# A change to a kernel

A Trainium2 kernel in raw Bass. Each change is traced through the code before it is run; then its result is given, and at the end why.

## The inputs

From the reference program:

~~~python
D_MODEL = 1024
BATCH = 1
SEQ = 512
DEPTH = 1
CHUNK = 64
D_MIX = D_MODEL
GDN_HEADS = 4
GDN_HEAD_DIM = 128
GDN_WIDTH = GDN_HEADS * GDN_HEAD_DIM
SC_WIDTH = D_MIX - GDN_WIDTH
SC_GROUPS = 8
GDN_CONV = 4
SC_CONV = 3
D_FF = -(-8 * D_MODEL // (3 * 256)) * 256
RMS_EPS = 1e-6
L2_EPS = 1e-6
Q_OFF = 0
K_OFF = GDN_WIDTH
V_OFF = 2 * GDN_WIDTH
Z_OFF = 3 * GDN_WIDTH
A_OFF = 4 * GDN_WIDTH
BETA_OFF = A_OFF + GDN_HEADS
SCB_OFF = BETA_OFF + GDN_HEADS
SCC_OFF = SCB_OFF + SC_WIDTH
SCH_OFF = SCC_OFF + SC_WIDTH
D_IN = SCH_OFF + SC_WIDTH
N_META = 16
BLOCK = 128
META_PAD = BLOCK - N_META
HEAD_DIM = 64
SB_HEADS = (D_MODEL // 2) // HEAD_DIM
RWKV_HEADS = (D_MODEL // 2) // HEAD_DIM
SB_WIDTH = SB_HEADS * HEAD_DIM
RWKV_WIDTH = RWKV_HEADS * HEAD_DIM
MIX_WIDTH = SB_WIDTH + RWKV_WIDTH
D_FF_2 = 2816
W_LORA = 32
A_LORA = 32
G_LORA = 96
N_RWKV_COLS = 3 * RWKV_WIDTH + W_LORA + A_LORA + G_LORA
IN_COLS = 3 * SB_WIDTH + N_RWKV_COLS
LNX_EPS = 64e-5
def setup_inputs(seed=0):
    out = dict(first_inputs(seed))
    for name, value in second_inputs(seed + 1).items():
        if name != "x":
            out[name + "_2"] = value
    return out
def setup_inputs(seed=0):
    import zlib
    import numpy as np
    out = dict(_drawn_inputs(seed))
    spreads = {}
    factors = {'norm1_w': 4.65,
     'gdn_norm_w': 24.492,
     'norm2_w': 8.0,
     'ffn1_norm_2': 5.991,
     'mix_norm_2': 3.909,
     'rwkv_w_up_2': 4.222,
     'rwkv_k_k_2': 196.776,
     'rwkv_k_a_2': 3.345,
     'rwkv_lnx_w_2': 190.497,
     'rwkv_lnx_b_2': 189.27,
     'ffn2_norm_2': 28.269,
     'final_norm_2': 22.672}
    for name, (base, spread) in spreads.items():
        noise = np.random.default_rng([zlib.crc32(name.encode()), seed]).standard_normal(out[name].shape)
        drawn = base * np.exp(spread * noise) if base else spread * noise
        out[name] = __import__('jax').numpy.asarray(drawn.astype(out[name].dtype))
    for name, factor in factors.items():
        out[name] = (out[name] * factor).astype(out[name].dtype)
    return out
~~~

## The kernel

This version passes the check below. Parts that the changes do not touch are left out, as marked.

~~~python
import concourse.bass as bass
from concourse import mybir
from contextlib import ExitStack
D = 1024
T1 = 512
NM = 16
T2 = T1 + NM
KT = 8
FT = 22
SLAB = 1024
EPS = 1e-6
KAPPA = 0.6065306597126334
PAD = 48
TP = T2 + PAD
NCH = 9
# ... lines 16 to 19 left out
for _n, _k in (("c", 8), ("b_ada", 48), ("norm1", 8), ("convq", 48), ("convs", 12), ("gdn", 1), ("norm2", 8),
               ("normf", 8), ("ffn1", 8), ("mix", 8), ("mu", 14), ("w0", 4), ("a0", 4), ("kk", 4), ("ka", 4),
               ("rk", 4), ("lnw", 4), ("lnb", 4), ("ffn2", 8), ("final", 8), ("alog", 1), ("dtb", 1)):
# ... lines 23 to 32 left out
IN_ORDER = [4, 5, 6, 7, 0, 1, 2, 3] + list(range(8, 28))
ORDER = [("ab", 0, 512, True)]
# ... lines 35 to 39 left out
for _w in ("f0", "f1", "f2"):
    if _w == "f2":
# ... lines 42 to 45 left out
        ORDER += [("w_out2", _i, SLAB, True) for _i in range(8)]
# ... lines 47 to 57 left out
CUTS = list(CUT)
# ... lines 59 to 62 left out
    def at(self, name, turn=0):
        return self.sem, turn * len(self.place) + self.place[name]
    def up(self, name, turn=0):
        self.n += 1
        assert self.at(name, turn)[1] == self.n, (self.sem.name, name, turn)
        return self.sem, 1
# ... lines 69 to 71 left out
    def at(self, item):
        return self.sem, item + 1
    def up(self, item):
        self.n += 1
        assert item + 1 == self.n, (self.sem.name, item)
        return self.sem, 1
def alternate(*streams):
    live = list(streams)
    while live:
# ... lines 81 to 86 stand in the diff
def pipeline(n, prepare, scan):
    ready, scanned = set(), set()
    def preparer(first):
        for i in range(first, n, 2):
            while i >= 2 and i - 2 not in scanned:
                yield
            yield from prepare(i)
            ready.add(i)
    def scanner():
        for i in range(n):
            while i not in ready:
                yield
            yield from scan(i)
            scanned.add(i)
    live = [scanner(), preparer(0), preparer(1)]
    while live:
        for s in list(live):
            if next(s, alternate) is alternate:
                live.remove(s)
            yield
def later_by(n, stream):
    for _ in range(n):
        yield
    yield from stream
def program(nc, xT, metaT, cols, consts, slabs, lup, gup, out):
    f32, f32r = mybir.dt.float32, mybir.dt.float32r
    ALU, ACT = mybir.AluOpType, mybir.ActivationFunctionType
    ve, ae, ge, te, se = nc.vector, nc.scalar, nc.gpsimd, nc.tensor, nc.sync
# ... lines 115 to 121 left out
    def sbuf(name, shape, dt=f32, st=top):
        return st.enter_context(nc.sbuf_tensor(name, shape, dt))
# ... lines 124 to 130 left out
    NR, NS = 4, 3
    X = sbuf("X", [128, KT, T2])
    HH = sbuf("HH", [128, KT, T2], f32r)
    HL = sbuf("HL", [128, KT, T2], f32r)
# ... lines 135 to 150 left out
    XF = X[:, :, :].rearrange("p k t -> p (k t)")
# ... lines 152 to 206 left out
    m2 = ExitStack()
    XSAVE = nc.dram_tensor("xsave", (128, KT * T1), f32, kind="Internal").ap()
    BSAVE = nc.dram_tensor("bsave", (128, 4 * T1), f32, kind="Internal").ap()
    KC[2] = sbuf("KC2", [128, 256], st=m2)
    QA = sbuf("QA", [128, 4, 512], st=m2)
    KA = sbuf("KA", [128, 4, 640], st=m2)
    VT = sbuf("VT", [128, 5, 512], st=m2)
    PM = sbuf("PM", [128, 1], st=m2)
    GUP = sbuf("GUP", [96, 512], st=m2)
    XG = sbuf("XG", [96, T2], st=m2)
    VB = sbuf("VB", [128, 4, 64 + TP], st=m2)
    AR = sbuf("AR", [128, 4, NCH, 2, 64], st=m2)
    BK = sbuf("BK", [128, 4, NCH, 2, 64], st=m2)
    WCC = sbuf("WCC", [128, 4, NCH], st=m2)
    KAM = sbuf("KAM", [128, 4], st=m2)
    m3 = ExitStack()
    LUP = sbuf("LUP", [64, 512], st=m3)
    RES = sbuf("RES", [128, TP], st=m3)
    LX = sbuf("LX", [64, T2], st=m3)
    SG = [sbuf(f"SG{i}", [128, 1 + TP], st=m3) for i in range(2)]
    VS = sbuf("VS", [128, 640], st=m3)
    R1, K1, SW, SA, CS, KK, EX = (XF[:, TP * i:TP * i + TP] for i in range(7))
# ... lines 229 to 233 left out
    ATT = [RAWS[:, 1792 * i:1792 * i + 1792] for i in range(2)]
    MM, SV, BKT = ([XF[:, 2112 * i + o:2112 * i + o + n].rearrange("p (h t) -> p h t", h=8) for i in range(2)]
                   for o, n in ((0, 1024), (1024, 512), (1536, 512)))
    RX = [sbuf(f"RX{i}", [128, 4, 64], st=m4) for i in range(2)]
    rinv = [Inverse(m4, f"rv{i}") for i in range(2)]
    m4.close()
    BON = sbuf("BON", [128, 4, 512], st=m2)
    EPL = sbuf("EPL", [128, 1], st=m2)
    TL = [sbuf(f"TL{i}", [128, 512], st=m2) for i in range(8)]
    m2.close()
    IH.append(sbuf("IHf2", [128, FT, T1], f32r))
    IL.append(sbuf("ILf2", [128, FT, T1], f32r))
    s_in, s_x, s_k0, s_k1, s_k2 = (sem(x) for x in ("s_in", "s_x", "s_k0", "s_k1", "s_k2"))
    s_ad = [sem(f"s_ad{i}") for i in range(8)]
    s_raw = [sem(f"s_raw{i}") for i in range(NR)]
    s_xs, s_bl, s_out = sem("s_xs"), sem("s_bl"), sem("s_out")
# ... lines 250 to 311 left out
    qa, qm = count("qa"), count("qm")
    hp = [steps(f"hp{i}", "z", "c") for i in range(2)]
    ho = [count(f"ho{i}") for i in range(2)]
    ha = [steps(f"ha{i}", "abs", "exp", "ln", "hi", "att") for i in range(2)]
    hs = [count(f"hs{i}") for i in range(2)]
# ... lines 317 to 320 left out
    cat2_hi, cat2_lo = count("cat2_hi"), count("cat2_lo")
    epl = count("epl")
    gn_p = [steps(f"gn_p{i}", "mean", "var", "gate") for i in range(4)]
    gn_d = [steps(f"gn_d{i}", "c", "n", "w", "b", "g") for i in range(4)]
    gn_a = [steps(f"gn_a{i}", "sq", "ln", "exp") for i in range(4)]
    gn_g = count("gn_g")
    gn_hi = count("gn_hi")
# ... lines 328 to 351 left out
    KHI = [HH[:, a:a + 4, :].rearrange("p k t -> p (k t)") for a in (0, 4)]
    KLO = [HL[:, a:a + 4, :].rearrange("p k t -> p (k t)") for a in (0, 4)]
# ... lines 354 to 366 left out
        return n_acc.at(sum(ADDED[x] for x in ADDED if x < q) + k - 1)
# ... lines 368 to 387 left out
    def tensor():
        def slab_gemm(which, j, ps, xh, xl, nk, halves, ready=None, m=128, first=True, last=True, k0=0, order=None):
# ... lines 390 to 392 left out
            for x, k in enumerate(order or range(nk)):
                if x:
                    yield
                if ready is not None:
# ... lines 397 to 422 left out
        def later_sums(n, *norms):
            for _ in range(n):
# ... lines 425 to 647 left out
        def feed_forward(f, q, *sums):
# ... lines 649 to 663 left out
            alternate(*(slab_gemm(name + "gu"[u], 0, free(u), HH, HL, KT, halves, normed(q)) for u in range(2)),
# ... lines 665 to 667 left out
            for job in range(2, 2 * FT):
                if f == 0 and job == 22:
                    ada_column(5, bank(7))
                finish(slab_gemm(name + "gu"[job % 2], job // 2, free(job), HH, HL, KT, halves))
# ... lines 672 to 693 left out
        def projected(which, j, job, ready=None):
            return slab_gemm(which, j, shifted_bank(job), HH, HL, KT, H2, ready)
        alternate(projected("lora", 0, 0, normed(4)), later_sums(6, 4))
# ... lines 697 to 717 left out
        def attention_inputs(i):
            for s in range(3):
                yield from projected("w_in2", 12 + 4 * s + i, 2 + 7 * i + 3 + s)
# ... lines 721 to 728 left out
        for i in range(4):
# ... lines 730 to 734 left out
            alternate(features(i), ai, ai, ai)
        bonus(3)
        def rw_prepare(n):
# ... lines 738 to 763 left out
            yield from invert(rinv[e], UP[e], p, d, a, rg[e], t, A, B)
        def rw_scan(n):
            e, t = n % 2, n // 2
            te.wait_ge(*ra[e].at("v", t))
            if n:
                te.wait_ge(*qd.at("w1", n - 1))
                if n > 1:
                    te.wait_ge(*qm.at(n - 2))
# ... lines 772 to 809 left out
        def heads():
            for i in range(4):
                for x, j in enumerate(BLOCKS):
                    r, n = 5 * i + x, LEN[j]
                    for b in range(2):
                        if x:
                            te.wait_ge(*ha[b].at("att", r - 1))
                        elif i:
                            te.wait_ge(*hs[b].at(i - 1))
                    for b, q in enumerate(HALF):
                        te.matmul(PS[:, b, 0:n], KA[q, i, 128 * j:128 * j + 128], QA[q, i, 512 - n:512], start=True,
                                  stop=True).then_inc(*hp[b].up("z", r))
                    for _ in range(7):
                        yield
                    for b in range(2):
                        te.wait_ge(*hd[b].at("lo", r))
                        for part in (KHI[b], KLO[b]):
                            ins = te.matmul(PS[:, b, 0:n], TRIR[:, :], part[:, KAT[x]:KAT[x] + n], start=False, stop=True,
                                            skip_group_check=True)
                        if x:
                            if x > 1:
                                te.wait_ge(*hl.at(6 * i + 2 * x - 4 + b))
                            m = LEN[j + 1]
                            for part in (KHI[b], KLO[b]):
                                ins = te.matmul(PS[:, b, n - m:n], ONER[:, :], part[:, 512:512 + m], start=False,
                                                stop=True, skip_group_check=True)
                        ins.then_inc(*hp[b].up("c", r))
                    for _ in range(3):
                        yield
                for b in range(2):
                    te.wait_ge(*ha[b].at("att", 5 * i + 4))
                    te.wait_ge(*hg[b].at("emask", 4 * i + 3))
                for j in range(5):
                    for b, q in enumerate(HALF):
                        h = 2 * i + b
                        ins = te.matmul(PS[q, b, 512 - LEN[j]:512], VT[:, j, 64 * h:64 * h + 64],
                                        ATT[b][:, OFF[j]:OFF[j] + LEN[j]], start=(j == 0), stop=(j == 4))
                        if j == 4:
                            ins.then_inc(*ho[b].up(i))
                yield
# ... lines 850 to 859 stand in the diff
            te.matmul(A, con("bones"), AR[:, i, 1:NCH, 1, :], start=True, stop=True).then_inc(*gn_p[i].up("mean"))
            yield
            yield
            te.wait_ge(*gn_a[i].at("sq"))
            te.matmul(A, con("bones"), TL[2 * i + 1][:, :], start=True, stop=True).then_inc(*gn_p[i].up("var"))
            yield
            yield
            yield
# ... lines 868 to 884 stand in the diff
                if m < 6:
                    te.wait_ge(*gn_d[m - 2].at("g"))
                else:
                    te.wait_ge(*wo2_x.at(m - 6))
                finish(slab_gemm("w_out2", m, bank(m % 6), HH, HL, KT, H1, joined2))
# ... lines 890 to 892 left out
    def vector():
# ... lines 894 to 913 left out
        def apply_norm(q, wcols, shift, t0):
# ... lines 915 to 917 left out
            def low(k):
                ve.wait_ge(*n_hi.at(z + k))
                ve.scalar_tensor_tensor(HL[:, k, t0:T2], TMP[k % 3][:, 0:n], shift[:, k:k + 1],
                                        HH[:, k, t0:T2].bitcast(f32), ALU.add,
                                        ALU.subtract).then_inc(*n_lo.up(z + k))
            for k in range(KT):
                if k >= 3:
                    ve.wait_ge(*n_lo.at(z + k - 3))
                ve.scalar_tensor_tensor(TMP[k % 3][:, 0:n], X[:, k, t0:T2], wcols[:, k:k + 1], RSTD[:, 0:n], ALU.mult,
# ... lines 927 to 929 left out
            low(KT - 1)
        def lower_folded(q, k, t0):
            z = 8 * NORMED[q]
            ve.wait_ge(*n_hi.at(z + k))
            ve.scalar_tensor_tensor(HL[:, k, t0:T2], X[:, k, t0:T2], folded(q, k), HH[:, k, t0:T2].bitcast(f32), ALU.mult,
                                    ALU.subtract).then_inc(*n_lo.up(z + k))
        def meta_tokens():
            mv = SQT[:, 0:256].rearrange("p (a k t) -> p a k t", a=2, k=KT)
            w = CV[:, COLS["ffn1"]:COLS["ffn1"] + 8]
            ve.tensor_tensor(WFN[:, :], CV[:, COLS["normf"]:COLS["normf"] + 8], w, ALU.mult).then_inc(*n_two.up("wfn"))
            ve.tensor_tensor(mv[:, 0], X[:, :, 0:NM], w.unsqueeze(2).broadcast_to([128, KT, NM]),
                             ALU.mult).then_inc(*n_two.up("x"))
        def meta_lower():
            mv = SQT[:, 0:256].rearrange("p (a k t) -> p a k t", a=2, k=KT)
            ve.wait_ge(*n_mh.at("hi"))
            ve.tensor_tensor(HL[:, :, 0:NM], mv[:, 0], HH[:, :, 0:NM].bitcast(f32), ALU.subtract).then_inc(*n_two.up("lo"))
            ve.wait_ge(*n_mh.at("sq"))
            ve.tensor_reduce(SQB[:, 0:NM], SQT[:, 128:256].rearrange("p (k t) -> p t k", k=KT), mybir.AxisListType.X,
# ... lines 948 to 1015 left out
        def project_rest():
            for i in range(10, 28):
                j = IN_ORDER[i]
                for _ in range(7):
# ... lines 1020 to 1053 left out
            for u in range(4):
                ve.wait_ge(*cat1_hi.at(u))
                ve.tensor_tensor(HL[:, 4 + u, NM:T2], YS[:, u, :], HH[:, 4 + u, NM:T2].bitcast(f32),
                                 ALU.subtract).then_inc(*cat1_lo.up(u))
# ... lines 1058 to 1100 left out
        def prepare(b):
# ... lines 1102 to 1113 left out
            for c, q in enumerate(HALF):
                ve.tensor_tensor(DC[e][q, :, :], g4[q, :, c, :], COLT[q, b, 0:4].unsqueeze(2).broadcast_to([64, 4, 64]),
                                 ALU.subtract).then_inc(*d.up(f"dc{c}", t))
# ... lines 1117 to 1126 left out
            for c, q in enumerate(HALF):
                ve.tensor_tensor(KDC[e][q, :], GL[e][q, c, :], COLT[q, b, 0:4],
                                 ALU.subtract).then_inc(*d.up(f"kd{c}", t))
# ... lines 1130 to 1136 left out
            ve.tensor_tensor(AT[e][:, :, :], h4(B[:, 0:256]), dv, ALU.mult).then_inc(*d.up("at", t))
# ... lines 1138 to 1150 left out
        def scan(b):
            e, t = b % 2, b // 2
            for c, q in enumerate(HALF):
# ... lines 1154 to 1158 left out
                ve.tensor_tensor(VN[q, :, :], VBT[e][q, :, :], h4(PS[q, 6, :]), ALU.subtract).then_inc(*sd.up("vn", n))
# ... lines 1160 to 1175 left out
        def lower_gated(i):
            ve.wait_ge(*gt_hi.at(i))
            ve.tensor_tensor(HL[:, 0:4, NM:T2][:, :, PARTS[i]], OG[:, 0:4, PARTS[i]],
                             HH[:, 0:4, NM:T2][:, :, PARTS[i]].bitcast(f32), ALU.subtract).then_inc(*gt_lo.up(i))
# ... lines 1180 to 1190 left out
        def feed_forward(f):
# ... lines 1192 to 1198 left out
            for j in range(FT):
# ... lines 1200 to 1209 left out
                if f:
# ... lines 1211 to 1214 left out
                    if f == 1 and 4 <= j < 12:
                        k = j - 4
                        ve.wait_ge(*n_rs.at("r2"))
                        ve.scalar_tensor_tensor(X[:, k, NM:T2], X[:, k, NM:T2], col("normf", k), L1R[:, 0:T1], ALU.mult,
# ... lines 1219 to 1227 left out
                ve.tensor_tensor(IL[f][:, j, :], t, IH[f][:, j, :].bitcast(f32),
                                 ALU.subtract).then_inc(*ff_lo.up(FT * f + j))
            for m in range(8):
                xv = two(X[:, m, 0:n]) if f == 1 else X[:, m, t0:T2]
# ... lines 1232 to 1240 left out
        def shifted(which, j, job, place, dst, mucol, rows):
# ... lines 1242 to 1246 left out
            ve.tensor_tensor(dst[0:rows], s[0:rows, 0:TP], s[0:rows, 1:1 + TP], ALU.subtract).then_inc(*sh.up("diff", job))
# ... lines 1248 to 1253 left out
        def attention_inputs(i):
            g, r = 2 + 7 * i, two(RSTD[:, :])
            for s in range(3):
                for _ in range(7):
# ... lines 1258 to 1273 left out
        def features(i):
# ... lines 1275 to 1285 left out
            ve.tensor_tensor(SW, CS, SW, ALU.subtract).then_inc(*fd.up("dcs", i))
# ... lines 1287 to 1313 left out
            ve.scalar_tensor_tensor(K1[:, 64:TP], R1[:, 64:TP], col("rk", i), K1[:, 64:TP], ALU.mult,
# ... lines 1315 to 1321 left out
        for i in range(4):
# ... lines 1323 to 1329 left out
            alternate(features(i), ai, ai, ai)
            bonus(i)
        def rw_prepare(n):
# ... lines 1333 to 1352 left out
            yield from invert(rinv[e], UP[e], p, d, a, t, A, B, RX[e][:, :, :],
                              lambda: n >= 2 and ve.wait_ge(*qp.at("x", n - 2)))
        def rw_scan(n):
# ... lines 1356 to 1374 left out
        def heads():
            for i in range(4):
                for x, j in enumerate(BLOCKS):
                    r, n = 5 * i + x, LEN[j]
                    for _ in range(4):
                        yield
                    for b in range(2):
                        t = TT[b][r % 2]
                        ve.wait_ge(*ha[b].at("ln", r))
                        ve.scalar_tensor_tensor(t[:, 0:n], PS[:, b, 0:n], 0.0, t[:, 0:n], ALU.max,
                                                ALU.add).then_inc(*hd[b].up("m", r))
                        if j == 0:
                            ve.wait_ge(*hd[b].at("m", r))
                            ve.wait_ge(*fz.at("pm"))
                            ve.tensor_scalar(t[:, 0:n], t[:, 0:n], PM[:, 0:1], None, ALU.mult).then_inc(*hm[b].up(i))
                    yield
                    if x > 1:
                        for b in range(2):
                            lower_sum(i, x - 1, b)
                    yield
                    for b in range(2):
                        ve.wait_ge(*ha[b].at("hi", r))
                        ve.scalar_tensor_tensor(KLO[b][:, KAT[x]:KAT[x] + n], TT[b][r % 2][:, 0:n], -1.0,
                                                KHI[b][:, KAT[x]:KAT[x] + n].bitcast(f32), ALU.mult,
                                                ALU.subtract).then_inc(*hd[b].up("lo", r))
                    for _ in range(4):
                        yield
                yield
        def lower_sum(i, x, b):
            n = LEN[BLOCKS[x]]
            ve.wait_ge(*hh.at(6 * i + 2 * x - 2 + b))
            ve.scalar_tensor_tensor(KLO[b][:, 512:512 + n], TT[b][(5 * i + x) % 2][:, 0:n], -1.0,
                                    KHI[b][:, 512:512 + n].bitcast(f32), ALU.mult,
                                    ALU.subtract).then_inc(*hl.up(6 * i + 2 * x - 2 + b))
        def attention_parts():
            for _ in range(ATT_TICKS):
                yield
            for j in range(4):
                yield
                ve.wait_ge(*cat2_hi.at(j))
                ve.tensor_tensor(HL[:, j, NM:T2], QA[:, j, :], HH[:, j, NM:T2].bitcast(f32),
                                 ALU.subtract).then_inc(*cat2_lo.up(j))
# ... lines 1417 to 1424 stand in the diff
            yield
            ve.wait_ge(*gn_p[i].at("mean"))
            ve.scalar_tensor_tensor(ch(t[:, :]), ch(A), -1.0 / 64, AR[:, i, 1:NCH, 1, :], ALU.mult,
                                    ALU.add).then_inc(*d.up("c"))
            yield
            yield
            yield
            ve.wait_ge(*gn_a[i].at("exp"))
            ve.tensor_tensor(t[:, :], t[:, :], s[:, :], ALU.mult).then_inc(*d.up("n"))
            ve.wait_ge(*d.at("n"))
            ve.tensor_scalar(t[:, :], t[:, :], col("lnw", i), col("lnb", i), ALU.mult, ALU.add).then_inc(*d.up("w"))
            ve.wait_ge(*d.at("w"))
            ve.wait_ge(s_bl, 16)
            ve.tensor_tensor(t[:, :], BON[:, i, :], t[:, :], ALU.add).then_inc(*d.up("b"))
            yield
# ... lines 1440 to 1450 stand in the diff
            ve.tensor_tensor(X[:, m, NM:T2], bank(m % 6), X[:, m, NM:T2], ALU.add).then_inc(*wo2_x.up(m))
        for k in range(KT):
            lower_folded(5, k, NM)
        feed_forward(2)
        ve.wait_ge(*n_rs.at("r6"))
        for k in range(5):
            ve.scalar_tensor_tensor(X[:, k, NM:T2], X[:, k, NM:T2], col("final", k), RSTD[:, 0:T1], ALU.mult,
                                    ALU.mult).then_inc(*n_out.up(k))
    def scalar():
        split = [0]
        def split_to(c):
            while split[0] <= min(c, len(CUTS) - 1):
# ... lines 1463 to 1467 left out
                ae.activation(WH[s % NS][:, 0:n], RAW[i % NR][:, 0:n], ACT.Copy).then_inc(*w_hi.up(s))
                split[0] += 1
        def begin(which, j, ahead=2, cap=len(CUTS)):
            split_to(min(CUT[which, j] + ahead, cap))
        def log_and_exp():
            ae.preload_act_table_set("natural_log_exp_and_others")
        def square(q, k, t0):
# ... lines 1475 to 1477 left out
            ae.activation((TMP[k % 3] if k else SQA)[:, 0:n], X[:, k, t0:T2],
                          ACT.Square).then_inc(*n_sq.up(8 * SQUARED[q] + k))
        def square_weighted(k):
            if k >= 3:
                ae.wait_ge(*n_acc2.at(k - 3))
            ae.activation((SQT, RSTD)[k % 2][:, 0:T1] if k else SQB[:, NM:T2], X[:, k, NM:T2], ACT.Square,
# ... lines 1484 to 1504 left out
        def upper_folded(q, k, t0):
            ae.activation(HH[:, k, t0:T2], X[:, k, t0:T2], ACT.Identity,
                          scale=folded(q, k)).then_inc(*n_hi.up(8 * NORMED[q] + k))
        def upper(q, shift, t0):
            z, n = 8 * NORMED[q], T2 - t0
            for k in range(KT):
                ae.wait_ge(*n_h.at(z + k))
                if shift is None:
                    ae.activation(HH[:, k, t0:T2], TMP[k % 3][:, 0:n], ACT.Copy).then_inc(*n_hi.up(z + k))
                else:
                    ae.activation(HH[:, k, t0:T2], TMP[k % 3][:, 0:n], ACT.Identity,
# ... lines 1516 to 1519 left out
        for k in range(KT):
            square(0, k, NM)
        ae.wait_ge(s_k0, 16)
        ae.activation(ONER[:, :], con("ones"), ACT.Copy).then_inc(*c_act.up("ones"))
        rstd(0, T1)
        begin("ab", 0, 1)
        upper(0, MOD[:, 0:8], NM)
        def evict(i):
# ... lines 1528 to 1534 left out
            ae.activation(STG[i % 2][:, 3:515], b, ACT.Copy).then_inc(*cv_ev.up(i))
# ... lines 1536 to 1552 left out
        begin("w_in", IN_ORDER[0], 1)
        for i in range(1, 10):
            begin("w_in", IN_ORDER[i], 1)
# ... lines 1556 to 1568 left out
            if i == 7:
                begin("w_in", IN_ORDER[8], 1)
# ... lines 1571 to 1576 left out
        begin("w_in", IN_ORDER[10], 1)
        evict(9)
        silu(8)
        begin("w_in", IN_ORDER[11], 1)
        l2_roots(4)
        def project_rest():
            for i in range(10, 28):
                j = IN_ORDER[i]
                begin("w_in", j, 1 if i < 24 else 2)
                for _ in range(8):
# ... lines 1587 to 1591 left out
                if i < 16:
                    ae.wait_ge(*gemm.at(CUT["w_in", j]))
                    ae.activation(Z[:, j - 12, :], bank(MAIN_AT["w", j] % 2), ACT.Copy).then_inc(*z_ev.up(j - 12))
# ... lines 1595 to 1597 left out
                elif (j - 16) % 3 == 0:
# ... lines 1599 to 1601 left out
                    ae.activation(YS[:, u, :], bank(MAIN_AT["w", j] % 2), ACT.Copy).then_inc(*sc_ev.up(u))
# ... lines 1603 to 1606 left out
            for u in range(4):
                ae.wait_ge(*sc.at("y", u))
                ae.wait_ge(*gemm.at(CUT["w_in", 27]))
                ae.activation(HH[:, 4 + u, NM:T2], YS[:, u, :], ACT.Copy).then_inc(*cat1_hi.up(u))
                yield
            begin("w_out", 1, 1)
        def invert(w, p, a, t, A, B):
            yield
            ae.wait_ge(*p.at("i2", t))
            ae.activation(w.L2, h4(B[:, 0:256]), ACT.Copy).then_inc(*a.up("l2", t))
            yield
            ae.wait_ge(*p.at("i3", t))
            ae.activation(w.U2, h4(A[:, 0:256]), ACT.Copy).then_inc(*a.up("u2", t))
# ... lines 1620 to 1622 left out
            ae.activation(w.LD, h4(A[:, 0:256]), ACT.Copy).then_inc(*a.up("l4", t))
# ... lines 1624 to 1626 left out
            ae.activation(w.L2, h4(A[:, 0:256]), ACT.Copy).then_inc(*a.up("l8", t))
# ... lines 1628 to 1630 left out
            ae.activation(w.U2, h4(A[:, 0:256]), ACT.Copy).then_inc(*a.up("y", t))
# ... lines 1632 to 1634 left out
            ae.activation(w.L2, h4(A[:, 0:256]), ACT.Copy).then_inc(*a.up("z2", t))
            yield
        def prepare(b):
# ... lines 1638 to 1660 left out
            ae.activation(VBT[e][:, :, :], h4(A), ACT.Copy).then_inc(*a.up("u", t))
            yield
            ae.wait_ge(*p.at("w", t))
            ae.activation(WT[e][:, 0:4, :], h4(B[:, 0:256]), ACT.Copy).then_inc(*a.up("w1", t))
        def scan(b):
            for n in (2 * b, 2 * b + 1):
                yield
                ae.wait_ge(*sp.at("o", n))
                ae.activation(OG[:, 0:4, 64 * n:64 * n + 64], h4(PS[:, 6, 0:256]), ACT.Copy).then_inc(*so.up(n))
# ... lines 1670 to 1681 left out
        def upper_gated(i):
            ae.wait_ge(*gt_y.at("z", (2, 3)[i]))
            ae.wait_ge(*gemm.at(CUT["w_in", 27]))
            ae.activation(HH[:, 0:4, NM:T2][:, :, PARTS[i]], OG[:, 0:4, PARTS[i]], ACT.Copy).then_inc(*gt_hi.up(i))
        pr, dr = project_rest(), later_by(DELTA_TICKS, pipeline(4, prepare, scan))
        alternate(pr, pr, dr, dr, pr, pr, dr, dr, dr)
        for i in range(2):
            upper_gated(i)
        for m in range(8):
            if m:
                begin("w_out", m)
# ... lines 1693 to 1696 left out
        def feed_forward(f, q):
            name, n = FFN[f], T2 if f == 1 else T1
            begin(name + "g", 0)
# ... lines 1700 to 1703 left out
            for j in range(FT):
                if f == 0 and j == 14:
                    ae.wait_ge(*n_two.at("x"))
                    mv = SQT[:, 0:256].rearrange("p (a k t) -> p a k t", a=2, k=KT)
                    ae.activation(HH[:, :, 0:NM], mv[:, 0], ACT.Copy).then_inc(*n_mh.up("hi"))
                    ae.activation(mv[:, 1], X[:, :, 0:NM], ACT.Square).then_inc(*n_mh.up("sq"))
                t = TMP[j % 3][:, 0:n]
                if j:
                    begin(name + "g", j)
                begin(name + "u", j)
# ... lines 1714 to 1723 left out
                ae.activation(IH[f][:, j, :], t, ACT.Copy).then_inc(*ff_hi.up(FT * f + j))
            for m in range(8):
                for t in range(3):
                    begin(name + "d", 3 * m + t)
# ... lines 1728 to 1741 left out
        ae.activation(TRIR[:, :], con("tri"), ACT.Copy).then_inc(*f_tri.up(0))
        begin("lora", 0, 2, last)
# ... lines 1744 to 1746 left out
        ae.activation(LX[32:64, :], R1[32:64, PAD:TP], ACT.Copy).then_inc(*lx.up("copy"))
        begin("lora", 1, 2, last)
# ... lines 1749 to 1781 left out
        def attention_inputs(i):
            for s in range(3):
                begin("w_in2", 12 + 4 * s + i, 2, last)
                for _ in range(7):
# ... lines 1786 to 1789 left out
            ae.activation(VT[:, 0:4, 128 * i:128 * i + 128], PS[:, b, :].rearrange("p (j t) -> p j t", j=4),
                          ACT.Copy).then_inc(*at_vt.up("t0", i))
            ae.activation(VT[:, 4, 128 * i:128 * i + 128], PS[:, b + 1, 0:128], ACT.Copy).then_inc(*at_vt.up("t1", i))
        for i in range(4):
            for s in range(3):
                begin("w_in2", 3 * i + s, 2, last)
            ai = attention_inputs(i)
            alternate(features(i), ai, ai, ai)
        log_and_exp()
        def rw_prepare(n):
# ... lines 1800 to 1805 left out
            ae.activation(BKT[e], h8(B), ACT.Copy).then_inc(*a.up("bt", t))
            ae.activation(SV[e][64:128], h8(A[64:128, :]), ACT.Copy).then_inc(*a.up("v", t))
            yield
            yield from invert(rinv[e], p, a, t, A, B)
        def rw_scan(n):
# ... lines 1811 to 1813 left out
            ae.activation(S2[0:64, :, 0, :], h4(PS[0:64, 7, 0:256]), ACT.Copy).then_inc(*qa.up(n))
            yield
            if n:
                ae.wait_ge(*qy.at(n - 1))
                ae.activation(AR[:, :, n, 1, :], h4(PS[:, 6, 0:256]), ACT.Copy).then_inc(*qm.up(n - 1))
            yield
        def heads():
            for i in range(4):
                for x, j in enumerate(BLOCKS):
                    r, n = 5 * i + x, LEN[j]
                    t = [TT[b][r % 2][:, 0:n] for b in range(2)]
                    for b in range(2):
                        ae.wait_ge(*hp[b].at("z", r))
                        if x >= 2:
                            ae.wait_ge(*ht.at(6 * i + 2 * x - 4 + b))
                        ae.activation(t[b], PS[:, b, 0:n], ACT.Abs).then_inc(*ha[b].up("abs", r))
                    yield
                    for b in range(2):
                        ae.wait_ge(*ha[b].at("abs", r))
                        ae.activation(t[b], t[b], ACT.Exp, scale=-1.0).then_inc(*ha[b].up("exp", r))
                    yield
                    for b in range(2):
                        ae.wait_ge(*ha[b].at("exp", r))
                        ae.activation(t[b], t[b], ACT.Ln, bias=1.0).then_inc(*ha[b].up("ln", r))
                    yield
                    if x in (2, 3, 4):
                        upper_sum(i, x - 1)
                    yield
                    yield
                    for b in range(2):
                        ae.wait_ge(*(hg[b].at("mask", 4 * i + x) if j else hm[b].at(i)))
                        ae.activation(KHI[b][:, KAT[x]:KAT[x] + n], t[b], ACT.Copy, scale=-1.0).then_inc(*ha[b].up("hi", r))
                    yield
                    yield
                    yield
                    for b in range(2):
                        ae.wait_ge(*hp[b].at("c", r))
                        ae.activation(ATT[b][:, OFF[j]:OFF[j] + n], PS[:, b, 0:n], ACT.Exp).then_inc(*ha[b].up("att", r))
                    yield
                    yield
                for b, q in enumerate(HALF):
                    ae.wait_ge(*ho[b].at(i))
                    ae.activation(QA[q, i, :], PS[q, b, :], ACT.Copy).then_inc(*hs[b].up(i))
                yield
        def upper_sum(i, x):
            r, n = 5 * i + x, LEN[BLOCKS[x]]
            for b in range(2):
                ae.wait_ge(*ht.at(6 * i + 2 * x - 2 + b))
                ae.activation(KHI[b][:, 512:512 + n], TT[b][r % 2][:, 0:n], ACT.Copy,
                              scale=-1.0).then_inc(*hh.up(6 * i + 2 * x - 2 + b))
        def attention_parts():
            for _ in range(ATT_TICKS):
                yield
            ae.wait_ge(*hp[0].at("c", 19))
            for j in range(4):
                ae.wait_ge(*hs[0].at(j))
                ae.wait_ge(*hs[1].at(j))
                ae.activation(HH[:, j, NM:T2], QA[:, j, :], ACT.Copy).then_inc(*cat2_hi.up(j))
# ... lines 1872 to 1879 stand in the diff
            ae.wait_ge(*gn_d[i].at("c"))
            ae.activation(s[:, :], t[:, :], ACT.Square).then_inc(*gn_a[i].up("sq"))
            yield
            yield
            ae.wait_ge(*gn_p[i].at("var"))
            ae.wait_ge(*epl.at(0))
            ae.activation(s[:, :], bank(2 + i), ACT.Ln, bias=EPL[:, 0:1], scale=1.0 / 64).then_inc(*gn_a[i].up("ln"))
            ae.wait_ge(*gn_a[i].at("ln"))
# ... lines 1888 to 1900 stand in the diff
            ae.wait_ge(*wo2_x.at(m))
            if m == 0:
                for b in range(2):
                    ae.wait_ge(*hd[b].at("lo", 19))
            square(5, m, NM)
        ae.wait_ge(*gemm.at(CUT["w_out2", 7]))
        for k in range(KT):
            upper_folded(5, k, NM)
        feed_forward(2, 5)
        for k in (5, 6, 7):
            ae.wait_ge(*squared(6, k))
            ae.activation(X[:, k, NM:T2], X[:, k, NM:T2], ACT.Identity,
                          scale=col("final", k)).then_inc(*n_pre.up(k - 5))
        rstd(6, T1)
    def gpsimd():
        split = [0]
        def split_to(c):
            while split[0] <= min(c, len(CUTS) - 1):
# ... lines 1919 to 1921 left out
                for a in range(0, n, 256):
                    p = slice(a, a + 256)
                    ins = ge.tensor_tensor(WL[s % NS][:, p], RAW[i % NR][:, p], WH[s % NS][:, p].bitcast(f32),
                                           ALU.subtract)
                ins.then_inc(*w_lo.up(s))
                split[0] += 1
        def begin(which, j, ahead=2, cap=len(CUTS)):
            split_to(min(CUT[which, j] + ahead, cap))
# ... lines 1930 to 1946 left out
        begin("w_in", IN_ORDER[10], 1)
        def project_rest():
            for i in range(10, 28):
                begin("w_in", IN_ORDER[i], 1 if i < 24 else 2)
                for _ in range(8):
                    yield
            for _ in range(4):
                yield
            begin("w_out", 1, 1)
        def invert(w, d, g, t, first=True):
# ... lines 1957 to 1961 left out
            for _ in range(10):
                yield
        def prepare(b):
            e, t = b % 2, b // 2
            for _ in range(5):
                yield
            yield from invert(inv[e], dp[e], gp[e], t)
            yield
        def scan(b):
            for _ in range(6):
                yield
        pr, dr = project_rest(), later_by(DELTA_TICKS, pipeline(4, prepare, scan))
        alternate(pr, pr, dr, dr, pr, pr, dr, dr, dr)
        for m in range(8):
            begin("w_out", m)
            if 0 < m < 7:
                add_squares(1, T1, m)
        def feed_forward(f):
            q, n = ((2, T1), (4, T2), (6, T1))[f]
            begin(FFN[f] + "u", FT - 1)
            for m in range(8):
                begin(FFN[f] + "d", 3 * m + 2, 2, last if f == 1 else len(CUTS))
# ... lines 1984 to 2000 left out
        ge.wait_ge(s_xs, 16)
# ... lines 2002 to 2004 left out
        ge.wait_ge(*fz.at("pm1"))
        ge.affine_select(out=PM[:, :], in_=PM[:, :], pattern=[[0, 1]], compare_op=ALU.is_ge, fill=0.0, base=-112,
                         channel_multiplier=1).then_inc(*fz.up("pm"))
        begin("w_in2", 23, 0)
# ... lines 2009 to 2014 stand in the diff
            yield
            yield
            yield
            yield from invert(rinv[e], rd[e], rg[e], t, False)
        def rw_scan(n):
# ... lines 2020 to 2022 left out
        def heads():
            for i in range(4):
                for x, j in enumerate(BLOCKS):
                    r, n = 5 * i + x, LEN[j]
                    for _ in range(4):
                        yield
                    if j:
                        for b in range(2):
                            ge.wait_ge(*hd[b].at("m", r))
                            keep_above(TT[b][r % 2][:, 0:128]).then_inc(*hg[b].up("mask", 4 * i + x))
                    yield
                    yield
                    yield
                    if x in (1, 2, 3):
                        for b in range(2):
                            t = TT[b][r % 2][:, 128:n]
                            ge.wait_ge(*hd[b].at("lo", r))
                            if x > 1:
                                ge.wait_ge(*ht.at(6 * i + 2 * x - 4 + b))
                            ge.tensor_tensor(t, t, TT[b][(r - 1) % 2][:, 0:n - 128],
                                             ALU.add).then_inc(*ht.up(6 * i + 2 * x - 2 + b))
                    yield
                    yield
                    if j:
                        for b in range(2):
                            ge.wait_ge(*ha[b].at("att", r))
                            keep_above(ATT[b][:, OFF[j]:OFF[j] + 128]).then_inc(*hg[b].up("emask", 4 * i + x))
                    yield
                yield
        rk, both = pipeline(NCH, rw_prepare, rw_scan), heads()
# ... lines 2053 to 2059 stand in the diff
                add_squares(5, T1, m)
        feed_forward(2)
        ge.wait_ge(*n_rs.at("r6"))
        for k in (5, 6, 7):
            ge.wait_ge(*n_pre.at(k - 5))
            ge.tensor_tensor(X[:, k, NM:T2], X[:, k, NM:T2], RSTD[:, 0:T1],
                             ALU.mult).then_inc(*n_outp.up(k - 5))
    def sync():
        loaded = [0]
        def load_to(name, j, ahead=0):
            while loaded[0] <= LOAD[name, j] + ahead:
                i = loaded[0]
                which, k, n, _ = ORDER[i]
                if i >= NR:
                    old, u, _, split = ORDER[i - NR]
                    se.wait_ge(*(w_lo.at(CUT[old, u]) if split else weighed(u)))
                se.dma_start(RAW[i % NR][:, 0:n], slabs[which][k, :, 0:n]).then_inc(s_raw[i % NR], 16)
                loaded[0] += 1
# ... lines 2078 to 2082 left out
        se.dma_start(CV[:, :], cols).then_inc(s_in, 16)
        se.dma_start(X[:, :, NM:T2], xv).then_inc(s_x, 16)
        for n, i in enumerate(ADA_PAIRS):
            if n == 2:
                se.dma_start(KC[0][:, :], consts[:, 0:NCON[0]]).then_inc(s_k0, 16)
            se.dma_start(ADA[:, 2 * i:2 * i + 2, :],
                         slabs["ada"][2 * i:2 * i + 2].rearrange("j p t -> p j t")).then_inc(s_ad[i], 16)
        load_to("ab", 0, NR - 1)
        se.wait_ge(*ada_col.at(1))
        se.dma_start(KC[1][:, :], consts[:, NCON[0]:a1]).then_inc(s_k1, 16)
        se.dma_start(YS[:, 0, :], consts[:, r1:r1 + 512]).then_inc(s_k1, 16)
        load_to("w_out", 3)
        se.wait_ge(*dp[1].at("qd", 1))
        se.wait_ge(*pp[1].at("kq", 1))
        se.dma_start(X[:, 4:8, NM:T2], xv[:, 4:8]).then_inc(s_x, 16)
        se.dma_start(X[:, 4:8, 0:NM], mv[:, 4:8]).then_inc(s_x, 16)
        se.wait_ge(*sp.at("o", 7))
        se.wait_ge(*sd.at("st3", 7))
        se.dma_start(X[:, 0:4, NM:T2], xv[:, 0:4]).then_inc(s_x, 16)
        se.dma_start(X[:, 0:4, 0:NM], mv[:, 0:4]).then_inc(s_x, 16)
        load_to("lora", 0, 3)
        se.wait_ge(*n_lo.at(31))
        se.dma_start(XSAVE.rearrange("p (k t) -> p k t", k=KT), X[:, :, NM:T2]).then_inc(s_xs, 16)
        se.dma_start(KC[2][:, :], consts[:, t2:t2 + 256]).then_inc(s_k2, 16)
        se.dma_start(RES[:, :], consts[:, r2:r2 + TP]).then_inc(s_k2, 16)
        se.dma_start(LUP[:, :], lup).then_inc(s_k2, 16)
        se.dma_start(GUP[:, :], gup).then_inc(s_k2, 16)
        def save_bonus(i):
            se.wait_ge(*fd.at("bn", i))
            se.dma_start(BSAVE[:, 512 * i:512 * i + 512], TMP[i % 3][:, 0:512]).then_inc(s_bs[i], 16)
        load_to("w_in2", 22)
        save_bonus(0)
# ... lines 2115 to 2129 stand in the diff
            se.wait_ge(*(n_out.at(k) if k < 5 else n_outp.at(k - 5)))
            se.dma_start(ov[:, k, :], X[:, k, NM:T2]).then_inc(s_out, 16)
        se.wait_ge(s_out, 128)
    sync()
# ... lines 2134 to 2138 left out
def host(inputs):
# ... lines 2140 to 2210 left out
    w["w_out2"] = tiles(g["w_out_2"][0])
# ... lines 2212 to 2223 left out
def kernel(**inputs):
    import numpy as _np
    import concourse.bacc as _bacc
    from concourse import mybir as _mybir
    from concourse.bass_utils import run_bass_kernel_spmd as _run
# ... lines 2229 to 2237 left out
~~~

## The check

Each version is built for the chip and then run in the instruction-level simulator with its race detector on. The run must end, and the outputs must be finite and agree with the reference within bounds. A version can fail by a data race, a semaphore race, a deadlock, NaN or inf, wrong values, a read of memory that it has not written, or a refusal by the build. The simulator fills memory that was never written with NaN and refuses most reads of bytes that still belong to an earlier tile. The race detector takes semaphore waits and drains, with what follows from them, as order. Queue order serves between TensorE's matmuls and transposes, except in the row-tile case below; on another engine it does not order a compute instruction's write after an earlier compute instruction's read, whatever the distance. It also counts as data races, when nothing orders them, two engines on one PSUM bank and 32-partition quadrant, reads included; two matmuls from different row tiles of one tiling mode into one bank and quadrant; and two Pool instructions in which different Q7 cores both read or both write the same 16 partitions, the cores being counted from each operand's start partition. A wait on an engine's compute instruction covers its earlier compute instructions. Most reads of SBUF or PSUM bytes last written under another tensor's name are refused, padding included.

## Change 1, to the kernel above

~~~diff
--- before.py
+++ after.py
@@ -81,6 +81,13 @@
         for s in list(live):
             if next(s, alternate) is alternate:
                 live.remove(s)
+def turns(*streams):
+    live = list(streams)
+    while live:
+        for s in list(live):
+            if next(s, alternate) is alternate:
+                live.remove(s)
+            yield
 def finish(stream):
     for _ in stream:
         pass
@@ -850,10 +857,6 @@
         te.wait_ge(*fd.at("f4", 3))
         te.wait_ge(*f_tri.at(0))
         te.wait_ge(*at_vt.at("t1", 3))
-        rk, both = pipeline(NCH, rw_prepare, rw_scan), heads()
-        alternate(rk, both, rk, both, rk, both, rk, both, rk)
-        def joined2(k):
-            te.wait_ge(*(cat2_lo.at(k) if k < 4 else gn_d[k - 4].at("g")))
         def group_norm(i):
             A = bank(2 + i)
             te.wait_ge(*qm.at(7))
@@ -868,17 +871,16 @@
             te.wait_ge(*gn_a[i].at("ln"))
             te.matmul(A, GUP[0:96, 128 * i:128 * i + 128], XG[0:96, NM:T2], start=True,
                       stop=True).then_inc(*gn_p[i].up("gate"))
+        def chunks_and_norm():
+            yield from pipeline(NCH, rw_prepare, rw_scan)
+            yield from turns(*(group_norm(i) for i in range(4)))
+        rk, both = chunks_and_norm(), heads()
+        alternate(rk, both, rk, both, rk, both, rk, both, rk)
+        def joined2(k):
+            te.wait_ge(*(cat2_lo.at(k) if k < 4 else gn_d[k - 4].at("g")))
         te.wait_ge(*hs[0].at(3))
         te.wait_ge(*hs[1].at(3))
         gens = [slab_gemm("w_out2", m, bank(m), HH, HL, KT, H1, joined2) for m in range(2)]
-        def attention_half():
-            yield
-            yield
-            for _ in range(4):
-                for g in gens:
-                    next(g)
-                yield
-        alternate(*(group_norm(i) for i in range(4)), attention_half())
         alternate(*gens)
         for m in range(8):
             if m >= 2:
@@ -1417,8 +1419,6 @@
         ve.wait_ge(*rz.at(0))
         for s in s_bs:
             ve.wait_ge(s, 16)
-        rk, both = pipeline(NCH, rw_prepare, rw_scan), heads()
-        alternate(rk, both, rk, both, rk, both, rk, both, rk, attention_parts())
         def group_norm(i):
             A, t, s = bank(2 + i), TL[2 * i], TL[2 * i + 1]
             d = gn_d[i]
@@ -1440,11 +1440,16 @@
             ve.wait_ge(*gn_p[i].at("gate"))
             ve.wait_ge(*d.at("b"))
             ve.tensor_tensor(t[:, :], t[:, :], A, ALU.mult).then_inc(*gn_g.up(i))
+        def chunks_and_norm():
+            yield from pipeline(NCH, rw_prepare, rw_scan)
+            ve.wait_ge(*qm.at(7))
+            yield from turns(*(group_norm(i) for i in range(4)))
+        rk, both = chunks_and_norm(), heads()
+        alternate(rk, both, rk, both, rk, both, rk, both, rk, attention_parts())
+        for i in range(4):
             ve.wait_ge(*gn_hi.at(i))
-            ve.tensor_tensor(HL[:, 4 + i, NM:T2], t[:, :], HH[:, 4 + i, NM:T2].bitcast(f32),
-                             ALU.subtract).then_inc(*d.up("g"))
-        ve.wait_ge(*epl.at(0))
-        alternate(*(group_norm(i) for i in range(4)))
+            ve.tensor_tensor(HL[:, 4 + i, NM:T2], TL[2 * i][:, :], HH[:, 4 + i, NM:T2].bitcast(f32),
+                             ALU.subtract).then_inc(*gn_d[i].up("g"))
         ve.wait_ge(s_xs, 32)
         for m in range(8):
             ve.wait_ge(*gemm.at(CUT["w_out2", m]))
@@ -1872,8 +1877,6 @@
                 yield
         for s in s_bs:
             ae.wait_ge(s, 16)
-        rk, both = pipeline(NCH, rw_prepare, rw_scan), heads()
-        alternate(rk, both, rk, both, rk, both, rk, both, rk, attention_parts())
         def group_norm(i):
             t, s = TL[2 * i], TL[2 * i + 1]
             yield
@@ -1888,13 +1891,16 @@
             ae.activation(s[:, :], s[:, :], ACT.Exp, scale=-0.5).then_inc(*gn_a[i].up("exp"))
             yield
             yield
+        def chunks_and_norm():
+            yield from pipeline(NCH, rw_prepare, rw_scan)
+            yield from turns(*(group_norm(i) for i in range(4)))
+        rk, both = chunks_and_norm(), heads()
+        alternate(rk, both, rk, both, rk, both, rk, both, rk, attention_parts())
+        ae.wait_ge(*hp[1].at("c", 19))
+        for i in range(4):
             ae.wait_ge(*gn_g.at(i))
-            ae.activation(HH[:, 4 + i, NM:T2], t[:, :], ACT.Copy).then_inc(*gn_hi.up(i))
-        def attention_half():
-            yield
-            yield
-            begin("w_out2", 0)
-        alternate(*(group_norm(i) for i in range(4)), attention_half())
+            ae.activation(HH[:, 4 + i, NM:T2], TL[2 * i][:, :], ACT.Copy).then_inc(*gn_hi.up(i))
+        begin("w_out2", 0)
         for m in range(8):
             if m:
                 begin("w_out2", m)
@@ -2009,6 +2015,7 @@
         ge.wait_ge(*fd.at("bn", 3))
         ge.wait_ge(*at_tr.at(3))
         ge.memset(SB[:, :, :, :], 0.0).then_inc(*rz.up(0))
+        ge.memset(EPL[:, :], 64e-5).then_inc(*epl.up(0))
         def rw_prepare(n):
             e, t = n % 2, n // 2
             yield
@@ -2053,7 +2060,6 @@
         alternate(rk, both, rk, both, rk, both, rk, both, rk)
         ge.wait_ge(*qm.at(7))
         ge.wait_ge(*qd.at("w1", 8))
-        ge.memset(EPL[:, :], 64e-5).then_inc(*epl.up(0))
         for m in range(8):
             begin("w_out2", m)
             if m:
@@ -2115,15 +2121,15 @@
         load_to("w_in2", 23)
         for i in range(1, 4):
             save_bonus(i)
-        for b in range(2):
-            se.wait_ge(*hs[b].at(3))
         se.wait_ge(*qm.at(7))
         se.wait_ge(*qd.at("w1", 8))
-        load_to("w_out2", 3)
-        se.dma_start(X[:, :, NM:T2], XSAVE.rearrange("p (k t) -> p k t", k=KT)).then_inc(s_xs, 16)
         for s in s_bs:
             se.wait_ge(s, 16)
         se.dma_start(BON[:, :, :].rearrange("p k t -> p (k t)"), BSAVE).then_inc(s_bl, 16)
+        se.dma_start(X[:, :, NM:T2], XSAVE.rearrange("p (k t) -> p k t", k=KT)).then_inc(s_xs, 16)
+        for b in range(2):
+            se.wait_ge(*ho[b].at(3))
+        load_to("w_out2", 3)
         load_to("f2d", 23)
         ov = out.rearrange("(k p) t -> p k t", p=128)
         for k in (0, 1, 5, 2, 3, 6, 4, 7):
~~~

### Trace

1. The hunks in order.
- H1: new generator `turns`, a round robin that yields after each step.
- H2, H3 (TensorE): `group_norm` (banks 2..5, `gn_p`, `qm`) moves into the `rk` stream beside `heads()` (banks 0, 1). `attention_half` is removed.
- H4, H5 (VectorE): the same move, plus `ve.wait_ge(*qm.at(7))`. The `HL[:, 4 + i]` writes come after the alternate. The wait on `epl` is removed.
- H6, H7 (ScalarE): the same move. The `HH[:, 4 + i]` writes come after the alternate, behind `hp[1].at("c", 19)`. `begin("w_out2", 0)` follows them.
- H8, H9 (GpSimd): the `EPL` memset moves from behind `qm.at(7)` and `qd.at("w1", 8)` to before the chunk pipeline.
- H10 (sync): the `hs` waits leave the BON and X loads. `load_to("w_out2", 3)` now waits on `ho[b].at(3)`.

2. Where EPL lies. The allocation order is `RX`, `rinv` with `st=m4`, then `m4.close()`, then `BON`, `EPL`, `TL` with `st=m2`. Leaving a tensor's context frees its bytes, so these three are placed after m3 and m4 have been given up. Per partition, BON is 4·512·4 = 8192 bytes, EPL 4 bytes and TL 8·2048 = 16384 bytes. If freed space is reused from its start, EPL lies about 8192 bytes into the former m3/m4 range. m3 holds LUP 2048, RES 2304 (TP = 576), LX 2112, SG 2·2308 and VS 2560, so it passes 8192. m4 holds the two RX (2048 together), the two `Inverse` objects and whatever lines 229 to 233 allocate. The `Inverse` class and those lines are left out, so the tensor under EPL is not named here.

3. Does m4 reach 8192 bytes? `invert` writes `w.L2`, `w.U2` and `w.LD` from `h4(A[:, 0:256])`, 256 fp32 = 1024 bytes each. Two objects give at least 6144 bytes, and with RX 8192. `rw_prepare` also passes `UP[e]`, and `rw_scan` writes `S2`, and GpSimd clears `SB`. Their allocation is not printed. The printed minimum therefore ends at the byte where EPL begins, and any further m4 tensor covers it. The old position of the memset, directly behind the waits for the last chunk, fits such an overlap.

4. The moved memset against the chunk pipeline. It now follows `ge.wait_ge(*fd.at("bn", 3))`, `at_tr.at(3)` and the `SB` memset. These order it after the m3 users. All nine chunks of `rw_prepare` and `rw_scan` come later. Is any m4 access ordered after `epl.up(0)`? The only printed wait left on `epl` is ScalarE's `ae.wait_ge(*epl.at(0))` in `group_norm`, after the pipeline. VectorE waits `rz.at(0)`, which is the SB memset, issued before the EPL memset, so that wait does not cover it. An indirect order is likely through `rg[e]`, raised by GpSimd's later `invert`, for accesses that come after it. Two cases follow. If the bytes under EPL are written early in chunk 0 or 1, or belong to SB itself, and no other wait orders the writes, a race is reported. If they are written behind an `rg` wait or another that orders them, the order holds, but the bytes are rewritten under the m4 name on each later use, through chunk 7 or 8.

5. The first read of EPL. `ae.activation(s[:, :], bank(2 + i), ACT.Ln, bias=EPL[:, 0:1], ...)` runs after chunk 8. `epl.at(0)` is long met, and nothing writes EPL again. In the second case of step 4 the bytes were last written under another tensor's name, which the check refuses. This rests on the overlap of steps 2 and 3.

6. TL writes against m4. VectorE's first TL write, `d.up("c")`, waits `gn_p[i].at("mean")`. That matmul follows TensorE's whole pipeline in queue order and `te.wait_ge(*qm.at(7))`. `qm.up(n - 1)` at n = 8 is ScalarE's last pipeline instruction, and it waits `qy.at(7)`. A wait on a compute instruction covers that engine's earlier compute instructions. VectorE's own `qd` "w1" of chunk 8 is the doubt: the removed `epl` wait used to carry `qd.at("w1", 8)`. Nothing printed replaces it on VectorE. Whether `qy.at(7)` or a TensorE wait covers it lies in lines 772 to 809 and 1356 to 1374, which are left out. A race there is possible, and it would come before the Ln.

7. PSUM. `heads()` uses `PS[:, b]` with b = 0, 1. `group_norm` uses banks 2..5, so the banks are disjoint. For i = 0 and i = 3 alike: "mean" write, VectorE read "c", ScalarE "sq" waits "c", "var" waits "sq", "ln" reads, "gate" waits "ln", VectorE waits "gate". The chain is unchanged. The Trainium skill, page "PSUM — Partial Sum Buffer", says collisions are per bank and quadrant, and none is added here.

8. HH and HL against KHI[1], KLO[1], which alias `[:, 4:8]`. The last TensorE read is `hp[1].up("c", 19)`, and ScalarE waits on it before writing `HH[:, 4]`. VectorE's "lo" 19 precedes "c" 19 through `te.wait_ge(*hd[b].at("lo", r))`. `hl` for i = 3 ends at 18 + 6 − 2 + 1 = 23, and TensorE waits 18 + 8 − 4 + 1 = 23 at x = 4. The HL write waits `gn_hi.at(i)`, which inherits all of this. Closed.

9. Sync. The BON load waits `qm.at(7)`, `qd.at("w1", 8)` and `s_bs`, which cover the pipeline. The X load overwrites XF, which holds MM, SV and BKT, under the same waits. The allocation of `TT` is not printed; if it lay in X or m4, dropping the `hs` waits would race. ATT lies in `RAWS`, last read by the matmuls that raise `ho[b].up(3)`, so the new wait closes the RAW loads. GpSimd's "emask" 15 precedes them through TensorE's wait.

10. Deadlock. The load behind `s_bl` waits on `qm`, `qd` and `s_bs`, no longer on the heads' `hs`. `turns` yields once per step on three engines. TensorE's `group_norm` has 5 printed yields, and the counts are unchanged. Inside the group: mean at TensorE round 0, "c" at VectorE round 1, then "sq", "var", "ln", "exp", "gate". Crossing with `heads()` depends on equal tick counts across engines, partly in omitted lines. No cycle is visible. `slab_gemm` for w_out2 starts after ScalarE's `begin("w_out2", 0)`, which no longer stands before `gn_hi`, and the loads need only `ho`.

11. Weighing. The sharpest change is the EPL memset, moved ahead of nine chunks that use the freed space EPL most likely shares. Given the overlap, the Ln's read of foreign-named bytes happens on every schedule. A race at the memset or at the first TL write is possible and would be met earlier, but depends on unprinted lines. The forecast is a refused read of `EPL[:, 0:1]`, with a data race second.

Verdict before the run: it reads memory that it has not written, or goes out of bounds (chance of passing: 22 in 100).

### Result

The version read memory that it had not written, or went out of bounds.

~~~text
RuntimeError: Attempt to read data for sbuf tensor EPL (id: 126) accessed memory that's potentially conflicting with
  - rv0XB (line 130, 
~~~

## Trying a fix

Steps 2, 3 and 5 found it: `EPL` lies over freed bytes, here those of `rv0XB`, an `Inverse` tensor; the message is cut after "line 130". The repair gives `EPL` its own bytes ahead of `m3`. Step 6 names a possible companion slip, the lost order after `qd.at("w1", 8)` before `TL`.

~~~diff
--- before.py
+++ after.py
@@ -227,4 +227,5 @@
     WCC = sbuf("WCC", [128, 4, NCH], st=m2)
     KAM = sbuf("KAM", [128, 4], st=m2)
+    EPL = sbuf("EPL", [128, 1], st=m2)
     m3 = ExitStack()
     LUP = sbuf("LUP", [64, 512], st=m3)
@@ -246,5 +247,4 @@
     m4.close()
     BON = sbuf("BON", [128, 4, 512], st=m2)
-    EPL = sbuf("EPL", [128, 1], st=m2)
     TL = [sbuf(f"TL{i}", [128, 512], st=m2) for i in range(8)]
     m2.close()
@@ -1444,4 +1444,5 @@
             yield from pipeline(NCH, rw_prepare, rw_scan)
             ve.wait_ge(*qm.at(7))
+            ve.wait_ge(*qd.at("w1", 8))
             yield from turns(*(group_norm(i) for i in range(4)))
         rk, both = chunks_and_norm(), heads()
~~~

`EPL` stays allocated through both later scopes, so no chunk tensor can take its bytes, and the early memset remains the last write before `Ln`. The added VectorE wait is on its own earlier instruction and closes no cycle. While `m3` or `m4` is open the total grows by 4 bytes plus any padding, which a full SBUF could refuse. A second fault among `TL`, the heads' buffers or the tick order may have been hidden. A pass is likelier than not. Chance of passing: 77 in 100.

The patched version passed the check.

The run confirms that `EPL` with bytes of its own, under the early memset, removes the refused read; the patched version was not run on a chip. The allocation cures the fault. The VectorE wait on `qd.at("w1", 8)` adds order that this fault did not need: it rests on left-out lines. The overlap with `heads()` stays; the `EPL` bytes are no longer shared.

## Why change 1 failed

The deciding rule is the check's: most reads of bytes last written under another tensor's name are refused, the `Ln`'s read of `EPL` among them. A wait on `epl.at(0)` shows only that the memset happened, not that the bytes still hold its value. Before the change, the memset stood behind `ge.wait_ge(*qm.at(7))` and `ge.wait_ge(*qd.at("w1", 8))`, after the chunks.

A chip would be harmed too: wherever inverse scratch is written over those bytes, the Ln takes it as bias instead of 64e-5 (not run).

The trace in hindsight. The forecast was right. Steps 2 and 5 decided it, and they hold. Step 3 rested on left-out lines and gave a lower bound; the message confirms the overlap. It names the other tensor but not how that tensor's writes are ordered against the memset. The patched version adds the VectorE wait on `qd.at("w1", 8)` that step 6 asked about, so its pass does not show whether that wait is needed. It still lacks the `hs` waits before the BON and X loads (step 9), and the simulator passed it. Steps 6, 9 and 10 rested on left-out lines; on the chip these are not run. Step 10 is wrong that the loads need only `ho`: `load_to("w_out2", 3)` also stands on the sync queue behind the waits on `qm`, `qd` and `s_bs`, and `load_to` itself waits until an older slab in the same buffer has been used.

To carry over. When a write is moved earlier in a raw Bass kernel, check whether its tensor was allocated after a scope closed. If it shares bytes with tensors of that scope, no use of those tensors may fall between its write and the last read of the value, or be unordered against either. Otherwise it needs bytes of its own, for example from an allocation made before that scope.
